# A change to a kernel

A Trainium2 kernel in Tile. Each change is traced through the code before it is run; then its result is given, and at the end why.

## The inputs

From the reference program:

~~~python
D_MODEL = 1024
BATCH = 1
SEQ = 1024
DEPTH = 2
DEC_BATCH = 1
DEC_SEQ = 512
PAST_LEN = 128
N_EVEN = (DEPTH + 1) // 2
N_ODD = DEPTH // 2
BLOCK = 128
ROPE_THETA = 10000.0
EPS = 1e-6
HEAD_DIM = 64
CONV_CH = D_MODEL // 2
CONV_WIDTH = 31
SWA_HEADS = (D_MODEL // 2) // HEAD_DIM
SWA_KV_HEADS = 2
WINDOW = 128
DIFF_HEADS = (D_MODEL // 2) // (2 * HEAD_DIM)
DIFF_WIDTH = DIFF_HEADS * 2 * HEAD_DIM
SSM_INNER = D_MODEL // 2
SSM_HEAD_DIM = 64
SSM_HEADS = SSM_INNER // SSM_HEAD_DIM
SSM_GROUPS = 2
SSM_STATE = 128
SSM_CONV = 5
SSM_CHUNK = 128
SSM_CONV_DIM = SSM_INNER + 2 * SSM_GROUPS * SSM_STATE
EVEN_SPLITS = (2 * CONV_CH, CONV_CH, SWA_HEADS * HEAD_DIM, SWA_KV_HEADS * HEAD_DIM,
               SWA_KV_HEADS * HEAD_DIM, SWA_HEADS * HEAD_DIM)
ODD_SPLITS = (DIFF_WIDTH, DIFF_WIDTH, DIFF_WIDTH, DIFF_WIDTH,
              SSM_INNER, SSM_CONV_DIM, SSM_HEADS, SSM_HEADS)
IN_EVEN = sum(EVEN_SPLITS)
IN_ODD = sum(ODD_SPLITS)
F32 = jnp.float32
~~~

The reference program's inputs, by name, type and shape:

~~~text
x_prompt: float32 [1, 1024, 1024]
x_sample: float32 [1, 512, 1024]
norm_g: float32 [2, 1024]
w_in0: float32 [1, 1024, 2816]
conv_w: float32 [1, 31, 512]
conv_b: float32 [1, 512]
conv_ln_g: float32 [1, 512]
conv_ln_b: float32 [1, 512]
sink: float32 [1, 8]
w_out0: float32 [1, 1024, 1024]
w_in1: float32 [1, 1024, 3600]
lambda_q1: float32 [1, 64]
lambda_k1: float32 [1, 64]
lambda_q2: float32 [1, 64]
lambda_k2: float32 [1, 64]
diff_norm_g: float32 [1, 128]
ssm_conv_w: float32 [1, 5, 1024]
ssm_conv_b: float32 [1, 1024]
dt_bias_f: float32 [1, 8]
dt_bias_b: float32 [1, 8]
a_log_f: float32 [1, 8]
a_log_b: float32 [1, 8]
d_skip: float32 [1, 8]
ssm_norm_g: float32 [1, 512]
w_out1: float32 [1, 1024, 1024]
final_norm_g: float32 [1024]
~~~

## The kernel

This version passes the check below.

~~~python
import math
from contextlib import ExitStack, nullcontext
import numpy as np
import concourse.bass as bass
import concourse.tile as tile
from concourse import mybir
from concourse._compat import with_exitstack
F32 = mybir.dt.float32
F32R = mybir.dt.float32r
AF = mybir.ActivationFunctionType
ALU = mybir.AluOpType
AX = mybir.AxisListType
PSUM = bass.MemoryType.PSUM
DRAM = bass.MemoryType.DRAM
P = 128
DM = 1024
KT = DM // P
CH = 512
EPS = 1e-6
BIG = -1e30
LAM_INIT = 0.8 - 0.6 * math.exp(-0.3 * 1)
PC_G0, PC_G1, PC_GF, PC_CB, PC_LG, PC_LB = 0, 8, 16, 24, 28, 32
PC_CW = 36
PC_SB = PC_CW + 124
PC_SW = PC_SB + 8
PC_DG = PC_SW + 40
PC_SG = PC_DG + 1
PC_DTB = PC_SG + 4
PC_AL = PC_DTB + 1
NPRM = PC_AL + 1
RW_SINK, RW_DS, RW_LAM = 0, 8, 16
NROW = 16 + 256
PHASES = {
    "A1": (dict(cs=2, a=2, xs=1, fir=3, y6=5), dict(pjx=4, msx=1)),
    "A2": (dict(raw=2, k4=3, v2=1, ct=9, ss=1, v4=1, m2=3, pT=3, pr=8, q6=2), dict(pjx=1, s1=3, trx=1)),
    "B1a": (dict(ct=5, ss=1, m2=4, a=3, y6=2), dict(pjx=5)),
    "B1b": (dict(rk=2, lk=4, cs=2, p4=4, x3=2, bc=2, xd=2, y=2, t=1, nx=4, pb=1, yc=2, zt=1), dict(sg=1, msx=2, trx=1)),
    "B2": (dict(k4=4, v2=1, v4=1, q6=2, raw=2, pr=4, m2=2, pT=2, ss=1, ct=2), dict(s1=4, msx=1)),
    "O1": (dict(m2=4, ct=8, ss=1), dict(pjx=5)),
}
SHARED = dict(wr=3, e2=4, bcs=1)
BANKS = dict(pj=1, tr=1, ms=1)
@with_exitstack
def trunk_kernel(ctx, tc, x_p, x_s, xt_p, xt_s, w0, w1, wdt, wo0, wo1, prm_d, row_d, cos_d, sin_d, cst_d, dlt_d, y_p, y_s):
    nc = tc.nc
    V, S, G, T_ = nc.vector, nc.scalar, nc.gpsimd, nc.tensor
    dma = nc.sync.dma_start
    def pool(name, bufs, **kw):
        return ctx.enter_context(tc.tile_pool(name=name, bufs=bufs, **kw))
    cp = pool("cp", 1)
    wp = pool("wp", 3)
    tp = pool("tp", 2)
    xp = pool("xp", 6)
    dp = pool("dp", 1, space=DRAM)
    pp = pool("pp", 1, space=PSUM)
    cnt = [0]
    def nm(s):
        cnt[0] += 1
        return f"{s}_{cnt[0]}"
    ph = {}
    def phase(name):
        if "stack" in ph:
            ph["stack"].close()
        st = ExitStack()
        if name is not None:
            ph["sb"], ph["ps"] = PHASES[name]
            kw = {} if not ph.get("on") else {"reuse_waits": "tile"}
            ph["on"] = True
            ph["sbp"] = {t: st.enter_context(tc.tile_pool(name=f"s{name}_{t}", bufs=1, **kw)) for t in ph["sb"]}
            ph["psp"] = {t: st.enter_context(tc.tile_pool(name=f"p{name}_{t}", bufs=1, space=PSUM, **kw))
                         for t in ph["ps"]}
        ph["stack"] = st
    def sb(tag, shape, dt=F32):
        if tag in SHARED:
            return wp.tile(list(shape), dt, tag=tag, name=nm(tag), bufs=SHARED[tag])
        return ph["sbp"][tag].tile(list(shape), dt, tag=tag, name=nm(tag), bufs=ph["sb"][tag])
    def pm(tag, shape=(P, CH)):
        extra = ph["ps"].get(tag + "x", 0)
        if extra:
            n = ph[tag] = (ph.get(tag, -1) + 1) % (BANKS[tag] + extra)
            if n >= BANKS[tag]:
                tag += "x"
        if tag in BANKS:
            return pp.tile(list(shape), F32, tag=tag, name=nm(tag), bufs=BANKS[tag])
        return ph["psp"][tag].tile(list(shape), F32, tag=tag, name=nm(tag), bufs=ph["ps"][tag])
    def x16():
        return xp.tile([P, KT, CH], F32R, tag="x16", name=nm("x16"))
    def tiny(n, tag, bufs=3):
        return tp.tile([P, n], F32, tag=tag, name=nm(tag), bufs=bufs)
    def const(shape, name, src=None, dt=F32):
        t = cp.tile(list(shape), dt, tag=name, name=name)
        if src is not None:
            dma(out=t, in_=src)
        return t
    def dram(shape, name, dt=F32):
        return dp.tile(list(shape), dt, tag=name, name=name)
    PAIR = (P, 2, CH)
    QUAD = (P, 4, P)
    HEADS = (P, 8, 64)
    prm = const([P, NPRM], "prm")
    cst = const([P, 5, P], "cst")
    ident = cst[:, 0, :]
    m_le, m_gt, m_ge, m_lt = (cst[:, i, :] for i in (1, 2, 3, 4))
    ones = const([P, P], "ones")
    V.memset(ones, 1.0)
    mean_w = const([P, P], "mean_w")
    V.memset(mean_w, 1.0 / 512)
    mhalf = const([P, 12], "mhalf")
    V.memset(mhalf, -0.5)
    SQ = [(x_p, y_p, 0, 2), (x_s, y_s, 2, 1)]
    XT = [xt_p, xt_s]
    CHUNKS = [(0, 0), (0, 1), (1, 0)]
    def xin(g):
        s, c = CHUNKS[g]
        return SQ[s][0].rearrange("(k p) t -> p k t", p=P)[:, :, c * CH:(c + 1) * CH]
    def yout(g):
        s, c = CHUNKS[g]
        return SQ[s][1].rearrange("(k p) t -> p k t", p=P)[:, :, c * CH:(c + 1) * CH]
    def pos(g):
        c = CHUNKS[g][1]
        return slice(c * CH, (c + 1) * CH)
    def tok(g):
        return slice(g * CH, (g + 1) * CH)
    TT = 3 * CH
    NBT = TT // P
    R = NBT * 8
    x1d = dram([P, KT, TT], "x1d")
    x2d = dram([P, KT, TT], "x2d")
    catd = [dram([P, KT, TT], f"cat{i}d") for i in range(2)]
    qd = [dram([4, P, TT], f"q{i}d") for i in range(2)]
    kd = [dram([1 if i == 0 else 4, P, TT], f"k{i}d") for i in range(2)]
    vd = [dram([1 if i == 0 else 4, P, NBT, P], f"v{i}d") for i in range(2)]
    gd = [dram([P, 4, TT], f"g{i}d") for i in range(4)]
    xbd = dram([P, NBT, 768], "xbd")
    bcd = dram([P, 4, TT], "bcd")
    pvd = dram([P, NBT, CH], "pvd")
    acd = dram([2, 3, R, P], "acd")
    nld = dram([2, NBT * 2, 12, P], "nld")
    def rstd_of(ssq, n, scale, eps=None):
        v = tiny(12, "v")
        if eps is None:
            V.tensor_scalar(out=v[:, 0:n], in0=ssq, scalar1=scale, scalar2=EPS, op0=ALU.mult, op1=ALU.add)
        else:
            V.scalar_tensor_tensor(out=v[:, 0:n], in0=ssq, scalar=scale, in1=eps, op0=ALU.mult, op1=ALU.add)
        r = tiny(12, "r")
        G.tensor_tensor(out=r[:, 0:n], in0=v[:, 0:n], in1=mhalf[:, 0:n], op=ALU.pow)
        return r
    def tok_sum(slabs, n=4, tag="ms"):
        acc = pm(tag, (P, 12))[:, 0:n]
        for t in range(n):
            for i, sl in enumerate(slabs):
                T_.matmul(acc[:, t:t + 1], sl[:, t * P:(t + 1) * P], ones[:, 0:1],
                          start=(i == 0), stop=(i == len(slabs) - 1))
        return acc
    def tok_bcast(r, n=4, copy=True):
        bc = pm("ms", (P, n * P))
        for t in range(n):
            ph["last"] = T_.matmul(bc[:, t * P:(t + 1) * P], r[:, t:t + 1].to_broadcast([P, P]), ident,
                                   start=True, stop=True)
        if not copy:
            return bc
        o = sb("bcs", (P, n * P))
        S.activation(out=o, in_=bc, func=AF.Copy)
        return o
    def split_into(x, xh, xl, eng, g=None):
        if g is None:
            S.activation(out=xh, in_=x, func=AF.Copy)
            eng.tensor_tensor(out=xl, in0=x, in1=xh.bitcast(F32), op=ALU.subtract)
        else:
            S.activation(out=xh, in_=x, func=AF.Copy, scale=g)
            V.scalar_tensor_tensor(out=xl, in0=x, scalar=g, in1=xh.bitcast(F32), op0=ALU.mult, op1=ALU.subtract)
    def scaled(x, gcol, k, bc, n=2):
        for i in range(n):
            V.scalar_tensor_tensor(out=x[:, i, :], in0=x[:, i, :], scalar=prm[:, gcol + k + i:gcol + k + i + 1],
                                   in1=bc, op0=ALU.mult, op1=ALU.mult)
    def wide(tag="y6"):
        return sb(tag, (P, 3, CH)) if tag == "y6" else sb("a", (P, 3, CH + 30))[:, :, 0:CH]
    def tok_load(g):
        sq, c = CHUNKS[g]
        if g:
            slot = xp.tile([P, 4, DM], F32, tag="x16", name=nm("x16"))
        xt = []
        for t in range(4):
            if g:
                xt.append(slot[:, t, :])
            else:
                xt.append(sb("cs", (P, DM)) if t < 2 else
                          sb("a", (P, 3, CH + 30)).rearrange("p g t -> p (g t)")[:, 0:DM])
            dma(out=xt[t], in_=XT[sq][c * CH + t * P:c * CH + (t + 1) * P, :])
        return xt
    def tok_ssq(xt):
        ssq = tiny(12, "ssq")[:, 0:4]
        for t in range(4):
            S.activation(out=xt[t], in_=xt[t], func=AF.Square, accum_out=ssq[:, t:t + 1])
        return ssq
    def x_load(g, ks):
        x, n = [], 3
        for k in range(ks.start, ks.stop, n):
            m = min(n, ks.stop - k)
            t = wide()[:, 0:m, :]
            dma(out=t, in_=xin(g)[:, k:k + m, :])
            x += [(t, k, m)]
        return x
    def norm_first(x, ssq, copy=True):
        bc = tok_bcast(rstd_of(ssq, 4, 1.0 / DM), 4, copy)
        gate_ins.append(ph["last"])
        xh, xl = x16(), x16()
        for t, k, n in x:
            for i in range(n):
                scaled(t[:, i:i + 1, :], PC_G0, k + i, bc, 1)
                split_into(t[:, i, :], xh[:, k + i, :], xl[:, k + i, :], G if (k + i) // 3 == 1 else V)
        return xh, xl
    gate_ins = []
    HK = KT // 2
    def load_w(src, n=P, order=(0, 1), early=False):
        r = {}
        for i in order:
            if early:
                raw = sb("xs", (P, HK, P))
                wh, wl = (sb("fir", (P, HK, P), F32R) for _ in range(2))
            else:
                raw = sb("wr", (P, HK, P))[:, :, 0:n]
                wh, wl = (wp.tile([P, HK, P], F32R, tag=tg, name=nm(tg))[:, :, 0:n] for tg in ("wh", "wl"))
            dma(out=raw, in_=src[:, HK * i:HK * i + HK, :])
            S.activation(out=wh, in_=raw, func=AF.Copy)
            G.tensor_tensor(out=wl, in0=raw, in1=wh.bitcast(F32), op=ALU.subtract)
            r[i] = (wh, wl)
        return r
    def proj(w, x, m=P, ks=tuple(range(KT)), after=None, k0=0):
        xh, xl = x
        acc = pm("pj")[0:m, :]
        for k in ks:
            wh, wl = w[k // HK]
            kk = k % HK
            with nullcontext() if after is None or k < k0 else tc.issue_after(after.ins):
                T_.matmul(acc, wh[:, kk, :], xh[:, k, :], start=(k == ks[0]), stop=False)
                T_.matmul(acc, wh[:, kk, :], xl[:, k, :], start=False, stop=False)
                T_.matmul(acc, wl[:, kk, :], xh[:, k, :], start=False, stop=(k == ks[-1]))
        return acc
    phase("A1")
    s = [tok_ssq(tok_load(0))]
    dma(out=prm, in_=prm_d)
    x = [x_load(0, range(0, 3))]
    dma(out=cst, in_=cst_d[:, 0:5, :])
    wg = load_w(w0[1], order=(0,))
    x[0] += x_load(0, range(3, 8))
    wg.update(load_w(w0[1], order=(1,)))
    wv = load_w(w0[0], order=(0,))
    wv.update(load_w(w0[0], order=(1,), early=True))
    xt = [tok_load(1)]
    x += [x_load(1, range(8))]
    xt += [tok_load(2)]
    s += [tok_ssq(xt[0])]
    xn = [norm_first(x[0], s[0], False), norm_first(x[1], s[1])]
    s += [tok_ssq(xt[1])]
    xn += [norm_first(x_load(2, range(8)), s[2])]
    w_first = wg, wv
    rows = const([P, 16], "rows", row_d[0, 0:16].partition_broadcast(P))
    cs_ = {}
    def load_cs():
        for n, src in (("cos", cos_d), ("sin", sin_d)):
            cs_[n] = sb("cs", (P, 1024))
            dma(out=cs_[n], in_=src)
    cr = const([P, 3, P], "cr", dt=F32R)
    ngt = sb("fir", (P, 2, P))
    dma(out=ngt, in_=cst_d[:, 5:7, :])
    V.tensor_copy(out=cr[:, 0, :], in_=ident)
    V.tensor_copy(out=cr[:, 1:3, :], in_=ngt)
    ident_r, neg_lo, neg_hi = cr[:, 0, :], cr[:, 1, :], cr[:, 2, :]
    cwh = const([P, 4, 32], "cwh")
    V.memset(cwh, 0.0)
    V.tensor_scalar(out=cwh[:, :, 0:31], in0=prm[:, PC_CW:PC_CW + 124].rearrange("p (j t) -> p j t", j=4), scalar1=0.5,
                    scalar2=None, op0=ALU.mult)
    cws = const([P, 4, 16], "cws")
    V.tensor_tensor(out=cws, in0=cwh[:, :, 0::2], in1=cwh[:, :, 1::2], op=ALU.add)
    cb2 = const([P, 4], "cb2")
    V.tensor_scalar(out=cb2, in0=prm[:, PC_CB:PC_CB + 4], scalar1=2.0, scalar2=None, op0=ALU.mult)
    dgs = const([P, 1], "dgs")
    V.tensor_scalar(out=dgs, in0=prm[:, PC_DG:PC_DG + 1], scalar1=1.0 - LAM_INIT, scalar2=None, op0=ALU.mult)
    nsink = const([P, 8], "nsink")
    V.tensor_scalar(out=nsink, in0=rows[:, RW_SINK:RW_SINK + 8], scalar1=-1.0, scalar2=None, op0=ALU.mult)
    acoef = const([40, 1], "acoef")
    S.activation(out=acoef, in_=prm[0:40, PC_AL:PC_AL + 1], func=AF.Exp)
    V.tensor_scalar(out=acoef, in0=acoef, scalar1=-1.0, scalar2=None, op0=ALU.mult)
    lt0 = sb("fir", (P, 2, 2, 64))
    dma(out=lt0.rearrange("p a b d -> p (a b d)"), in_=row_d[0, RW_LAM:RW_LAM + 256].partition_broadcast(P))
    lpr = sb("fir", (P, 2, 64))
    V.tensor_tensor(out=lpr, in0=lt0[:, :, 0, :], in1=lt0[:, :, 1, :], op=ALU.mult)
    ls = const([P, 2], "ls")
    V.tensor_reduce(out=ls, in_=lpr, axis=AX.X, op=ALU.add)
    S.activation(out=ls, in_=ls, func=AF.Exp)
    nlam = const([P, 1], "nlam")
    V.tensor_tensor(out=nlam, in0=ls[:, 1:2], in1=ls[:, 0:1], op=ALU.subtract)
    V.tensor_scalar(out=nlam, in0=nlam, scalar1=-LAM_INIT, scalar2=None, op0=ALU.add)
    rk, lk, cyc = [], [], {"n": -1}
    def load_rk():
        t = sb("p4", (P, 768))[0:35]
        dma(out=t, in_=dlt_d)
        for i in range(4):
            if i < 2:
                r = sb("rk", (35, 8, P), F32R)
                for h in range(2):
                    V.tensor_copy(out=r[:, 4 * h:4 * h + 4, :], in_=t[:, 0:512].rearrange("p (a b) -> p a b", a=4))
                rk.append(r)
            l = sb("lk", (35, 2, P), F32R)
            V.tensor_copy(out=l, in_=t[:, 512:768].rearrange("p (a b) -> p a b", a=2))
            lk.append(l)
    def gate(acc, dst):
        t = sb("e2", (P, CH))
        S.activation(out=t, in_=acc, func=AF.Silu)
        dma(out=dst, in_=t)
    def gate2(acc, dst):
        t = sb("e2", (P, CH))
        S.activation(out=t, in_=acc, func=AF.Tanh, scale=0.5)
        V.scalar_tensor_tensor(out=t, in0=t, scalar=1.0, in1=acc, op0=ALU.add, op1=ALU.mult)
        dma(out=dst, in_=t)
    def rope(acc, scale, g, dst):
        cs = pos(g)
        r, rs = sb("e2", (P, CH)), sb("e2", (P, CH))
        S.activation(out=r, in_=acc, func=AF.Copy, scale=scale)
        for b in range(4):
            o = b ^ 1
            dma(out=rs[32 * b:32 * b + 32, :], in_=r[32 * o:32 * o + 32, :])
        V.tensor_tensor(out=r, in0=r, in1=cs_["cos"][:, cs], op=ALU.mult)
        G.tensor_tensor(out=rs, in0=rs, in1=cs_["sin"][:, cs], op=ALU.mult)
        V.tensor_tensor(out=r, in0=r, in1=rs, op=ALU.add)
        dma(out=dst[:, tok(g)], in_=r)
    def to_tok(src, n=4):
        pt = pm("tr", (P, n, P))
        for t in range(n):
            T_.transpose(pt[:, t, :], src[:, t * P:(t + 1) * P], ident)
        return pt
    def vproj(acc, g, dst):
        vt = sb("e2", (P, CH))
        S.activation(out=vt, in_=acc, func=AF.Copy)
        pt = to_tok(vt)
        vo = sb("e2", QUAD)
        S.activation(out=vo, in_=pt, func=AF.Copy)
        dma(out=dst[:, 4 * g:4 * g + 4, :], in_=vo)
    def each(w, fn):
        for g in range(3):
            fn(proj(w, xn[g]), g)
    def padded(pad):
        a = sb("a", (P, 3, CH + 2 * pad))
        for g, o in ((0, 0), (1, pad + CH), (2, 0), (2, pad + CH)):
            V.memset(a[:, g, o:o + pad], 0.0)
        return a
    def halo(a, pad):
        V.tensor_copy(out=a[:, 0, pad + CH:2 * pad + CH], in_=a[:, 1, pad:2 * pad])
        V.tensor_copy(out=a[:, 1, 0:pad], in_=a[:, 0, CH:CH + pad])
    GO = (2, 0, 1)
    cv, cvs = [], {}
    def glu_units(j):
        st_ = {}
        def one(g):
            if g == 0:
                st_["w"] = (load_w(w0[2 * j + 1]), load_w(w0[2 * j])) if j else w_first
                st_["a"] = padded(15)
            wg, wv = st_["w"]
            th = sb("e2", (P, CH))
            S.activation(out=th, in_=proj(wg, xn[g]), func=AF.Tanh, scale=0.5)
            V.scalar_tensor_tensor(out=st_["a"][:, g, 15:15 + CH], in0=th, scalar=1.0, in1=proj(wv, xn[g], after=gate_ins[g + 1] if j == 0 and g < 2 else None, k0=(2, 4, 0)[g]),
                                   op0=ALU.add, op1=ALU.mult)
        return st_, [lambda g=g: one(g) for g in range(3)]
    def conv_units(j, st_):
        def begin():
            a = st_["a"]
            halo(a, 15)
            xs = sb("xs", (P, 3, 271))
            V.tensor_tensor(out=xs, in0=a[:, :, 0::2], in1=a[:, :, 1::2], op=ALU.add)
            st_["xs"] = xs
            f = [sb("fir", (P, 3, n)) for n in (256, 257, 256)]
            st_["f"] = f
            V.tensor_scalar(out=f[0], in0=a[:, :, 1:512:2], scalar1=cwh[:, j, 0:1],
                            scalar2=prm[:, PC_CB + j:PC_CB + j + 1], op0=ALU.mult, op1=ALU.add)
            V.tensor_scalar(out=f[1], in0=a[:, :, 0:513:2], scalar1=cwh[:, j, 1:2], scalar2=None, op0=ALU.mult)
            V.tensor_scalar(out=f[2], in0=xs[:, :, 0:256], scalar1=cws[:, j, 0:1], scalar2=cb2[:, j:j + 1],
                            op0=ALU.mult, op1=ALU.add)
        def taps(s0, s1):
            a, xs, f = st_["a"], st_["xs"], st_["f"]
            for t in range(s0, s1):
                V.scalar_tensor_tensor(out=f[0], in0=a[:, :, 2 * t + 1:2 * t + 512:2], scalar=cwh[:, j, 2 * t:2 * t + 1],
                                       in1=f[0], op0=ALU.mult, op1=ALU.add)
                if t < 15:
                    V.scalar_tensor_tensor(out=f[1], in0=a[:, :, 2 * t:2 * t + 513:2],
                                           scalar=cwh[:, j, 2 * t + 1:2 * t + 2], in1=f[1], op0=ALU.mult, op1=ALU.add)
                V.scalar_tensor_tensor(out=f[2], in0=xs[:, :, t:t + 256], scalar=cws[:, j, t:t + 1],
                                       in1=f[2], op0=ALU.mult, op1=ALU.add)
        def end():
            f = st_["f"]
            y = sb("y6", (P, 3, CH))
            V.tensor_tensor(out=y[:, :, 1::2], in0=f[0], in1=f[1][:, :, 1:257], op=ALU.add)
            V.tensor_tensor(out=f[0], in0=f[0], in1=f[1][:, :, 0:256], op=ALU.add)
            V.tensor_tensor(out=y[:, :, 0::2], in0=f[2], in1=f[0], op=ALU.subtract)
            cv.append(y)
            if j == 1:
                cvs["s"] = wide()
            if j:
                V.tensor_tensor(out=cvs["s"], in0=cv[0] if j == 1 else cvs["s"], in1=y, op=ALU.add)
        return [begin] + [lambda i=i: taps(i, i + 3) for i in range(1, 16, 3)] + [end]
    def conv_ln():
        sm = cvs["s"]
        for g in GO:
            mu = pm("ms")
            T_.matmul(mu, mean_w, sm[:, g, :], start=True, stop=True)
            for j in range(4):
                y = cv[j][:, g, :]
                V.tensor_tensor(out=y, in0=y, in1=mu, op=ALU.subtract)
                sq = sm[:, g, :] if j == 0 else sb("fir", (P, CH))
                S.activation(out=sq, in_=y, func=AF.Square)
                if j:
                    V.tensor_tensor(out=sm[:, g, :], in0=sm[:, g, :], in1=sq, op=ALU.add)
            bc = tok_bcast(rstd_of(tok_sum([sm[:, g, :]], 4, "tr"), 4, 1.0 / 512), 4, False)
            for j in range(4):
                y = cv[j][:, g, :]
                V.tensor_tensor(out=y, in0=y, in1=bc, op=ALU.mult)
                S.activation(out=y, in_=y, func=AF.Silu, scale=prm[:, PC_LG + j:PC_LG + j + 1],
                             bias=prm[:, PC_LB + j:PC_LB + j + 1])
        for j in range(4):
            dma(out=catd[0][:, j, :], in_=cv[j].rearrange("p g t -> p (g t)"))
    def load_k(src, t0, T):
        kk = []
        for t in range(2):
            lr = slice(64 - 64 * t, 128 - 64 * t)
            raw = sb("raw", (P, T))
            for a in range(2):
                dma(out=raw[64 * a:64 * a + 64], in_=src[64 * t:64 * t + 64, t0:t0 + T])
            kt = sb("k4", (P, T), F32R)
            S.activation(out=kt, in_=raw, func=AF.Copy)
            G.tensor_tensor(out=kt[lr], in0=raw[lr], in1=kt[lr].bitcast(F32), op=ALU.subtract)
            kk.append(kt)
        return kk
    def load_q(n, srcs):
        raw = sb("raw", (P, 2, n))
        for t in range(2):
            for a in range(2):
                srcs(raw[64 * a:64 * a + 64, t], t)
        q = sb("q6", (P, 3, n), F32R)
        S.activation(out=q[:, 0:2], in_=raw, func=AF.Copy)
        for t in range(2):
            hr = slice(64 * t, 64 * t + 64)
            G.tensor_tensor(out=q[hr, 2], in0=raw[hr, t], in1=q[hr, t].bitcast(F32), op=ALU.subtract)
        return q
    def swa_units(s):
        _, _, g0, ncs = SQ[s]
        t0, T = g0 * CH, ncs * CH
        NB = T // P
        st_ = {}
        def start():
            st_["k"] = load_k(kd[0][0], t0, T)
            vt = sb(f"v{NB // 2}", (P, NB, P))
            dma(out=vt, in_=vd[0][0, :, t0 // P:t0 // P + NB, :])
            st_["v"] = vt
        def block(b):
            kk, vtok = st_["k"], st_["v"]
            k0, k1 = max(b - 1, 0), min(b + 2, NB)
            nk = k1 - k0
            tq = slice(t0 + b * P, t0 + (b + 1) * P)
            q = load_q(CH, lambda d, t: dma(out=d.rearrange("p (j t) -> p j t", j=4),
                                            in_=qd[0][:, 64 * t:64 * t + 64, tq].rearrange("j p t -> p j t")))
            q = q.rearrange("p g (j t) -> p g j t", j=4)
            nmx = tiny(8, "nmx")
            oacc = pm("ms", QUAD)
            for g in range(2):
                hr = slice(64 * g, 64 * g + 64)
                hs = slice(4 * g, 4 * g + 4)
                den = tiny(4, "den")
                prs = []
                for j in range(4):
                    o = pm("s1")[:, 0:nk * P]
                    T_.matmul(o, q[:, g, j, :], kk[g][:, k0 * P:k1 * P], start=True, stop=False)
                    T_.matmul(o, q[hr, 2, j, :], kk[g][hr, k0 * P:k1 * P], start=False, stop=False)
                    if k0 < b:
                        T_.matmul(o[:, 0:P], ident_r, neg_lo, start=False, stop=(k1 == b + 1))
                    if k1 > b + 1:
                        T_.matmul(o[:, (nk - 1) * P:nk * P], ident_r, neg_hi, start=False, stop=True)
                    mx = nmx[:, 4 * g + j:4 * g + j + 1]
                    V.tensor_reduce(out=mx, in_=o, axis=AX.X, op=ALU.max, negate=True)
                    V.tensor_tensor(out=mx, in0=mx, in1=nsink[:, 4 * g + j:4 * g + j + 1], op=ALU.min)
                    pr = sb("pr", (P, 384))[:, 0:nk * P]
                    S.activation(out=pr, in_=o, func=AF.Exp, bias=mx, accum_out=den[:, j:j + 1])
                    prs.append(pr)
                es = tiny(4, "es")
                V.tensor_tensor(out=es, in0=nmx[:, hs], in1=rows[:, RW_SINK + 4 * g:RW_SINK + 4 * g + 4], op=ALU.add)
                S.activation(out=es, in_=es, func=AF.Exp)
                V.tensor_tensor(out=den, in0=den, in1=es, op=ALU.add)
                V.reciprocal(out=den, in_=den)
                for j in range(4):
                    G.tensor_scalar(out=prs[j], in0=prs[j], scalar1=den[:, j:j + 1], scalar2=1.0, op0=ALU.mult,
                                    op1=ALU.mult)
                for kb in range(nk):
                    pt = pm("tr", QUAD)
                    for j in range(4):
                        T_.transpose(pt[:, j, :], prs[j][:, kb * P:(kb + 1) * P], ident)
                    pT = sb("pT", QUAD)
                    if kb % 2 == 1:
                        S.activation(out=pT, in_=pt, func=AF.Copy)
                    else:
                        V.tensor_copy(out=pT, in_=pt)
                    T_.matmul(oacc[hr], vtok[:, k0 + kb, hr], pT, start=(kb == 0), stop=(kb == nk - 1))
            ot = sb("m2", QUAD)
            S.activation(out=ot, in_=oacc, func=AF.Copy)
            dma(out=catd[0][:, 4:8, tq], in_=ot)
        return [start] + [lambda b=b: block(b) for b in range(NB)]
    KO = {4: tuple(range(8)), 0: (4, 5, 6, 7, 0, 1, 2, 3)}
    def cat_load(cat, gts, g, gcol=None):
        xh, xl = x16(), x16()
        for k in KO[0 if gcol else 4]:
            t = sb("ct", (P, CH))
            dma(out=t, in_=cat[:, k, tok(g)])
            if k in gts:
                u = sb("ct", (P, CH))
                dma(out=u, in_=gts[k][:, k % 4, tok(g)])
                V.scalar_tensor_tensor(out=t, in0=t, scalar=0.5, in1=u, op0=ALU.mult, op1=ALU.mult)
            gk = None if gcol is None or k < 4 else prm[:, gcol + k - 4:gcol + k - 3]
            split_into(t, xh[:, k, :], xl[:, k, :], V if k % 3 else G, gk)
        return xh, xl
    def out_units(wo, load, res, spill, g, k0):
        st_ = {}
        def begin():
            st_["c"] = load()
        def tile_(j):
            w = load_w(wo[j], P, (0, 1) if k0 else (1, 0))
            rt = sb("e2", (P, CH))
            dma(out=rt, in_=res(g, j))
            V.tensor_tensor(out=rt, in0=proj(w, st_["c"], P, KO[k0]), in1=rt, op=ALU.add)
            dma(out=spill[:, j, tok(g)], in_=rt)
            if j == 0:
                st_["ss"] = sb("ss", (P, CH))
                S.activation(out=st_["ss"], in_=rt, func=AF.Square)
            else:
                sq = sb("m2", (P, CH))
                S.activation(out=sq, in_=rt, func=AF.Square)
                V.tensor_tensor(out=st_["ss"], in0=st_["ss"], in1=sq, op=ALU.add)
        return st_, [begin] + [lambda j=j: tile_(j) for j in range(KT)]
    def out_norm(st_, spill, g, gcol, last):
        bc = tok_bcast(rstd_of(tok_sum([st_["ss"]]), 4, 1.0 / DM))
        if not last:
            xh, xl = x16(), x16()
        for k in range(KT):
            t = sb("ct", (P, CH))
            dma(out=t, in_=spill[:, k, tok(g)])
            V.scalar_tensor_tensor(out=t, in0=t, scalar=prm[:, gcol + k:gcol + k + 1], in1=bc, op0=ALU.mult, op1=ALU.mult)
            if last:
                dma(out=yout(g)[:, k, :], in_=t)
            else:
                split_into(t, xh[:, k, :], xl[:, k, :], V if k % 3 else G)
        if not last:
            xn[g] = (xh, xl)
    def xbc(j):
        w = load_w(w1[j])
        a = padded(2)
        for g in GO:
            S.activation(out=a[:, g, 2:2 + CH], in_=proj(w, xn[g]), func=AF.Copy)
        halo(a, 2)
        acc = sb("y6", (P, 3, CH))
        wc = PC_SW + 5 * j
        V.tensor_scalar(out=acc, in0=a[:, :, 0:CH], scalar1=prm[:, wc:wc + 1],
                        scalar2=prm[:, PC_SB + j:PC_SB + j + 1], op0=ALU.mult, op1=ALU.add)
        for t in range(1, 5):
            V.scalar_tensor_tensor(out=acc, in0=a[:, :, t:t + CH],
                                   scalar=prm[:, wc + t:wc + t + 1], in1=acc, op0=ALU.mult, op1=ALU.add)
        S.activation(out=acc, in_=acc, func=AF.Silu)
        if j >= 4:
            dma(out=bcd[:, j - 4, :], in_=acc.rearrange("p g t -> p (g t)"))
        if j < 6:
            for g in range(3):
                pt = to_tok(acc[:, g, :])
                vo = sb("m2", QUAD)
                S.activation(out=vo, in_=pt, func=AF.Copy)
                dma(out=xbd[:, 4 * g:4 * g + 4, j * P:(j + 1) * P], in_=vo)
    a_t = cp.tile([P, 2, NBT, 8], F32, tag="a_t", name="a_t")
    d_t = cp.tile([P, 2, NBT, 8], F32, tag="d_t", name="d_t")
    ed = cp.tile([P, 2, 3, NBT, 8], F32, tag="ed", name="ed")
    def dtproj():
        wd = load_w(wdt, 40)
        xb, e, u = (sb("a", (P, 3, CH))[0:40] for _ in range(3))
        for g in GO:
            V.tensor_scalar(out=xb[:, g, :], in0=proj(wd, xn[g], 40), scalar1=prm[0:40, PC_DTB:PC_DTB + 1], scalar2=None,
                            op0=ALU.add)
        V.scalar_tensor_tensor(out=e, in0=xb, scalar=-1.0, in1=xb, op0=ALU.mult, op1=ALU.max)
        S.activation(out=e, in_=e, func=AF.Exp, scale=-1.0)
        V.tensor_scalar(out=u, in0=e, scalar1=1.0, scalar2=None, op0=ALU.add)
        V.scalar_tensor_tensor(out=e, in0=u, scalar=-1.0, in1=e, op0=ALU.add, op1=ALU.subtract)
        S.activation(out=u, in_=u, func=AF.Ln)
        V.tensor_tensor(out=u, in0=u, in1=e, op=ALU.subtract)
        V.scalar_tensor_tensor(out=u, in0=xb, scalar=0.0, in1=u, op0=ALU.max, op1=ALU.add)
        V.tensor_scalar(out=e, in0=u, scalar1=acoef, scalar2=None, op0=ALU.mult)
        for g in range(3):
            for src, dst in ((u, d_t), (e, a_t)):
                pt = pm("tr", (P, 4, 40))
                for t in range(4):
                    T_.transpose(pt[:, t, :], src[:, g, t * P:(t + 1) * P], ident[0:40, 0:40])
                for f in range(2):
                    V.tensor_copy(out=dst[:, f, 4 * g:4 * g + 4, :], in_=pt[:, :, 32 * f:32 * f + 8])
        for f, mats in enumerate(((m_le, m_gt, ones), (m_ge, m_lt, ones))):
            pd = pm("tr", (P, 3, NBT, 8))
            for i, m in enumerate(mats):
                T_.matmul(pd[:, i], m, a_t[:, f], start=True, stop=True)
            S.activation(out=ed[:, f], in_=pd, func=AF.Exp)
        V.tensor_tensor(out=ed[:, :, 1], in0=ed[:, :, 1], in1=d_t, op=ALU.mult)
        for f in range(2):
            pc = pm("tr", (P, 2, P))[0:R]
            T_.matmul(pc[:, 0, :], a_t[:, f], m_le if f == 0 else m_ge, start=True, stop=True)
            T_.transpose(pc[:, 1, :], d_t[:, f].rearrange("p b h -> p (b h)"), ident)
            ac = sb("m2", (P, 2, P))[0:R]
            V.tensor_copy(out=ac[:, 0, :], in_=pc[:, 0, :])
            V.tensor_scalar(out=ac[:, 1, :], in0=pc[:, 1, :], scalar1=1e-37, scalar2=None, op0=ALU.max)
            S.activation(out=ac[:, 1, :], in_=ac[:, 1, :], func=AF.Ln)
            V.tensor_tensor(out=ac[:, 1, :], in0=ac[:, 1, :], in1=ac[:, 0, :], op=ALU.subtract)
            pr = sb("a", (P, 2, 3, P), F32R)[0:R]
            for i in range(3):
                V.tensor_copy(out=pr[:, :, i, :], in_=ac)
                if i < 2:
                    V.tensor_tensor(out=ac, in0=ac, in1=pr[:, :, i, :].bitcast(F32), op=ALU.subtract)
            prf = pr.bitcast(F32)
            for i in range(3):
                dma(out=acd[f, i], in_=prf[:, 0, i, :])
                dma(out=nld[f, :, 4 * i:4 * i + 4, :], in_=prf[:, 1, i, :])
    def bch(a):
        return a.unsqueeze(2).to_broadcast([P, 8, 64])
    def ssd_units(s):
        _, _, g0, ncs = SQ[s]
        b0, NB = g0 * 4, ncs * 4
        st_ = {"prev": None}
        def load_x(b):
            t = sb("x3", (P, 768))
            dma(out=t, in_=xbd[:, b0 + b, :])
            return t
        def state(xb, b, f):
            xd = sb("xd", HEADS)
            G.tensor_tensor(out=xd, in0=xb[:, 0:512].rearrange("p (h d) -> p h d", h=8), in1=bch(ed[:, f, 1, b0 + b, :]),
                            op=ALU.mult)
            acc = pm("ms", HEADS)
            for g in range(2):
                T_.matmul(acc[:, 4 * g:4 * g + 4, :], xb[:, 512 + P * g:512 + P * g + P], xd[:, 4 * g:4 * g + 4, :],
                          start=True, stop=True)
            nx = sb("nx", HEADS)
            if st_["prev"] is None:
                V.tensor_copy(out=nx, in_=acc)
            else:
                V.tensor_tensor(out=nx, in0=st_["prev"], in1=bch(ed[:, f, 2, b0 + b, :]), op=ALU.mult)
                V.tensor_tensor(out=nx, in0=nx, in1=acc, op=ALU.add)
            st_["prev"] = nx
        def back(b):
            if b == NB - 1:
                st_["prev"] = None
            state(load_x(b), b, 1)
            dma(out=pvd[:, b0 + b - 1, :], in_=st_["prev"].rearrange("p h d -> p (h d)"))
        def main(b):
            if b == 0:
                st_["prev"] = None
            xb = load_x(b)
            bc = sb("bc", QUAD)
            dma(out=bc, in_=bcd[:, :, (b0 + b) * P:(b0 + b + 1) * P])
            x8 = xb[:, 0:512].rearrange("p (h d) -> p h d", h=8)
            es = []
            for f in range(2):
                c = cyc["n"] = (cyc["n"] + 1) % 4
                sg = pm("sg", (P, 8, P))
                r = rk[c % 2]
                G.dma_start(out=r[32:35], in_=acd[f, :, 8 * (b0 + b):8 * (b0 + b) + 8, :])
                G.dma_start(out=lk[c][0:12], in_=nld[f, 2 * (b0 + b):2 * (b0 + b) + 2].rearrange("a r l -> r a l"))
                for h in range(2):
                    o = sg[:, 4 * h:4 * h + 4, :]
                    T_.matmul(o, lk[c][:, h, :], r[:, 4 * h:4 * h + 4, :], start=True, stop=False)
                    T_.matmul(o, ident_r, (neg_lo if f == 0 else neg_hi).unsqueeze(1).to_broadcast([P, 4, P]),
                              start=False, stop=True)
                e = sb("p4", (P, 8, P))
                S.activation(out=e, in_=sg, func=AF.Exp)
                es.append(e)
            V.tensor_tensor(out=es[0], in0=es[0], in1=es[1], op=ALU.add)
            cb = pm("tr", (P, 2, P))
            for g in range(2):
                T_.matmul(cb[:, g, :], bc[:, g, :], bc[:, 2 + g, :], start=True, stop=True)
            mv = es[0].rearrange("p (g h) l -> p g h l", g=2)
            V.tensor_tensor(out=mv, in0=mv, in1=cb.unsqueeze(2).to_broadcast([P, 2, 4, P]), op=ALU.mult)
            y = sb("y", HEADS)
            G.tensor_tensor(out=y, in0=x8, in1=bch(rows[:, RW_DS:RW_DS + 8]), op=ALU.mult)
            yd = pm("ms", HEADS)
            for h in range(8):
                T_.matmul(yd[:, h, :], es[0][:, h, :], x8[:, h, :], start=True, stop=True)
            V.tensor_tensor(out=y, in0=y, in1=yd, op=ALU.add)
            prevs = [st_["prev"], None]
            if b < NB - 1:
                pb = sb("pb", HEADS)
                dma(out=pb, in_=pvd[:, b0 + b, :].rearrange("p (h d) -> p h d", h=8))
                prevs[1] = pb
            for f in range(2):
                if prevs[f] is None:
                    continue
                yo = pm("ms", HEADS)
                for g in range(2):
                    T_.matmul(yo[:, 4 * g:4 * g + 4, :], bc[:, 2 + g, :], prevs[f][:, 4 * g:4 * g + 4, :],
                              start=True, stop=True)
                t = sb("t", HEADS)
                V.tensor_tensor(out=t, in0=yo, in1=bch(ed[:, f, 0, b0 + b, :]), op=ALU.mult)
                V.tensor_tensor(out=y, in0=y, in1=t, op=ALU.add)
            if b < NB - 1:
                state(xb, b, 0)
            pt = to_tok(y.rearrange("p h d -> p (h d)"))
            ts = slice((b0 + b) * P, (b0 + b + 1) * P)
            z = sb("zt", QUAD)
            dma(out=z, in_=gd[2][:, :, ts])
            yc = sb("yc", QUAD)
            V.tensor_tensor(out=yc, in0=pt, in1=z, op=ALU.mult)
            S.activation(out=z, in_=yc, func=AF.Square)
            bcp = tok_bcast(rstd_of(tok_sum([z[:, j, :] for j in range(4)], 1), 1, 1.0 / 512), 1, False)
            V.tensor_tensor(out=yc, in0=yc, in1=bcp.unsqueeze(1).to_broadcast([P, 4, P]), op=ALU.mult)
            dma(out=catd[1][:, 4:8, ts], in_=yc)
        return [lambda b=b: back(b) for b in range(NB - 1, 0, -1)] + [lambda b=b: main(b) for b in range(NB)]
    def diff_units(s, h, cs=None):
        _, _, g0, ncs = SQ[s]
        t0, T = g0 * CH, ncs * CH
        NB = T // P
        st_ = {}
        def start():
            st_["k"] = load_k(kd[1][h], t0, T)
            vt = sb(f"v{NB // 2}", (P, NB, P))
            dma(out=vt, in_=vd[1][h, :, t0 // P:t0 // P + NB, :])
            st_["v"] = vt
        def block(b):
            kk, vtok = st_["k"], st_["v"]
            if b % 4 == 0:
                st_["q"] = load_q(CH, lambda d, t: dma(out=d, in_=qd[1][h, 64 * t:64 * t + 64,
                                                                         t0 + b * P:t0 + b * P + CH]))
                st_["o"], st_["e"] = sb("m2", (P, CH)), tiny(4, "e4")
            q = st_["q"]
            qs = slice((b % 4) * P, (b % 4 + 1) * P)
            nmx, den = tiny(2, "nmx2"), tiny(4, "den4").rearrange("p (t c) -> p t c", t=2)
            prs = []
            for t in range(2):
                hr = slice(64 * t, 64 * t + 64)
                scs, mx = [], tiny(2, "mx2")
                for kc in range(ncs):
                    ks = slice(kc * CH, (kc + 1) * CH)
                    o = pm("s1")
                    T_.matmul(o, q[:, t, qs], kk[t][:, ks], start=True, stop=False)
                    T_.matmul(o, q[hr, 2, qs], kk[t][hr, ks], start=False, stop=True)
                    V.tensor_reduce(out=mx[:, kc:kc + 1] if ncs > 1 else nmx[:, t:t + 1], in_=o, axis=AX.X, op=ALU.max,
                                    negate=True)
                    scs.append(o)
                if ncs > 1:
                    V.tensor_tensor(out=nmx[:, t:t + 1], in0=mx[:, 0:1], in1=mx[:, 1:2], op=ALU.min)
                pr = sb("pr", (P, ncs, CH))
                for kc in range(ncs):
                    S.activation(out=pr[:, kc, :], in_=scs[kc], func=AF.Exp, bias=nmx[:, t:t + 1],
                                 accum_out=den[:, t, kc:kc + 1])
                prs.append(pr)
            if ncs > 1:
                V.tensor_tensor(out=den[:, :, 0], in0=den[:, :, 0], in1=den[:, :, 1], op=ALU.add)
            den = den[:, :, 0]
            V.tensor_scalar(out=st_["e"][:, b % 4:b % 4 + 1], in0=den[:, 0:1], scalar1=den[:, 0:1], scalar2=EPS,
                            op0=ALU.mult, op1=ALU.mult)
            V.reciprocal(out=den[:, 1:2], in_=den[:, 1:2])
            V.scalar_tensor_tensor(out=den[:, 1:2], in0=den[:, 1:2], scalar=nlam, in1=den[:, 0:1], op0=ALU.mult,
                                   op1=ALU.mult)
            V.scalar_tensor_tensor(out=prs[0], in0=prs[1], scalar=den[:, 1:2], in1=prs[0], op0=ALU.mult, op1=ALU.add)
            oacc = pm("ms", (P, P))
            for kc in range(ncs):
                pt = to_tok(prs[0][:, kc, :])
                pT = sb("pT", QUAD)
                S.activation(out=pT, in_=pt, func=AF.Copy)
                for i in range(4):
                    kt = 4 * kc + i
                    T_.matmul(oacc, vtok[:, kt, :], pT[:, i, :], start=(kt == 0), stop=(kt == NB - 1))
            S.activation(out=st_["o"][:, qs], in_=oacc, func=AF.Copy)
            if b % 4 == 3:
                o = st_["o"]
                g = g0 + b // 4
                sq = sb("m2", (P, CH))
                S.activation(out=sq, in_=o, func=AF.Square)
                bc = tok_bcast(rstd_of(tok_sum([sq]), 4, 1.0 / P, st_["e"]))
                V.scalar_tensor_tensor(out=o, in0=o, scalar=dgs, in1=bc, op0=ALU.mult, op1=ALU.mult)
                dma(out=catd[1][:, h, tok(g)], in_=o)
        return [start] + [lambda b=b: block(b) for b in (range(NB) if cs is None else range(4 * cs, 4 * cs + 4))]
    def merge(a, f):
        na, nf, j = len(a), len(f), 0
        for i, u in enumerate(a):
            u()
            while j < nf and (j + 1) * na <= (i + 1) * nf:
                f[j]()
                j += 1
        for u in f[j:]:
            u()
    def tile_units(i, w, fn, order=(2, 0, 1)):
        st_ = {}
        def one(g):
            if g == order[0]:
                st_["w"] = load_w(w[i])
            fn(proj(st_["w"], xn[g]), g)
        return [lambda g=g: one(g) for g in order]
    N3 = (0, 1, 2)
    def kqv0(i):
        if i == 0:
            return tile_units(8, w0, lambda acc, g: rope(acc, 1.0, g, kd[0][0]), N3)
        if i == 1:
            return tile_units(9, w0, lambda acc, g: vproj(acc, g, vd[0][0]), N3)
        return tile_units(8 + i, w0, lambda acc, g: rope(acc, 0.125, g, qd[0][i - 2]), N3)
    def ag(j):
        return tile_units(18 + j, w0, lambda acc, g: gate2(acc, gd[0][:, j, tok(g)]), N3)
    def bg(j, order=N3):
        return tile_units(14 + j, w0, lambda acc, g: gate2(acc, gd[1][:, j, tok(g)]), order)
    def run(us):
        for u in us:
            u()
    gl = [glu_units(j) for j in range(4)]
    cu = [conv_units(j, gl[j][0]) for j in range(4)]
    run(gl[0][1])
    load_cs()
    q = [kqv0(i) for i in range(6)]
    merge(gl[1][1] + q[0], cu[0])
    merge(gl[2][1] + q[1], cu[1])
    merge(gl[3][1] + q[2], cu[2])
    merge(q[3] + q[4] + q[5], cu[3])
    conv_ln()
    run(ag(0) + ag(1))
    phase("A2")
    res0 = lambda g, j: xin(g)[:, j, :]
    so = [out_units(wo0, lambda g=g: cat_load(catd[0], {k: gd[k // 4] for k in range(8)}, g), res0, x1d, g, 4) for g in range(3)]
    uS, uP = swa_units(1), swa_units(0)
    merge(uS + uP[:2], ag(2) + ag(3) + bg(0) + bg(1) + bg(2, (2,)) + bg(3, (2,)) + so[2][1][:1])
    merge(uP[2:5], bg(2, (0, 1)) + bg(3, (0, 1)))
    merge(uP[5:6], so[2][1][1:])
    out_norm(so[2][0], x1d, 2, PC_G1, False)
    merge(uP[6:], so[0][1][:6])
    run(so[0][1][6:])
    phase("B1a")
    run(so[1][1][:1])
    out_norm(so[0][0], x1d, 0, PC_G1, False)
    run(so[1][1][1:])
    out_norm(so[1][0], x1d, 1, PC_G1, False)
    dtproj()
    for j in range(8):
        xbc(j)
    def kqv1(h):
        return (tile_units(8 + 3 * h, w1, lambda acc, g: rope(acc, 1.0, g, kd[1][h]))
                + tile_units(9 + 3 * h, w1, lambda acc, g: rope(acc, 0.125, g, qd[1][h]))
                + tile_units(10 + 3 * h, w1, lambda acc, g: vproj(acc, g, vd[1][h])))
    def zg(j):
        return tile_units(20 + j, w1, lambda acc, g: gate(acc, gd[2][:, j, tok(g)]))
    def cg(h):
        return tile_units(24 + h, w1, lambda acc, g: gate2(acc, gd[3][:, h, tok(g)]))
    run(zg(0) + zg(1) + zg(2) + zg(3))
    phase("B1b")
    load_cs()
    load_rk()
    sS, sP = ssd_units(1), ssd_units(0)
    units = []
    for i in range(0, 16):
        units += sP[i:i + 1] + (sS[i // 2:i // 2 + 1] if i % 2 == 0 else [])
    fl = kqv1(0) + kqv1(1) + kqv1(2) + kqv1(3)
    merge(units[:11], fl[:6])
    merge(units[11:], fl[6:])
    phase("B2")
    res1 = lambda g, j: x1d[:, j, tok(g)]
    so = [out_units(wo1, lambda g=g: cat_load(catd[1], {k: gd[3] for k in range(4)}, g, PC_SG), res1, x2d, g, 0) for g in range(3)]
    dS, dP = [], []
    for h in range(4):
        dS += diff_units(1, h)
        dP += diff_units(0, h)
    merge(dS, cg(0) + cg(1))
    merge(dP[:18], cg(2) + cg(3))
    merge(dP[18:], so[2][1])
    run(so[0][1][:1])
    run(so[1][1][:1])
    out_norm(so[2][0], x2d, 2, PC_GF, True)
    run(so[0][1][1:])
    phase("O1")
    out_norm(so[0][0], x2d, 0, PC_GF, True)
    run(so[1][1][1:])
    out_norm(so[1][0], x2d, 1, PC_GF, True)
    phase(None)
def _tiles(w, cols):
    n = len(cols) // 128
    a = np.asarray(w)[:, cols].reshape(8, 128, n, 128)
    return np.ascontiguousarray(a.transpose(2, 1, 0, 3))
def _cols(v):
    return np.asarray(v).reshape(-1, 128).T
def _rope_tables():
    inv = (np.float32(1.0) / np.power(np.float32(10000.0), np.arange(0, 64, 2, dtype=np.float32) / np.float32(64)))
    f = np.arange(1024, dtype=np.float32)[:, None] * inv.astype(np.float32)[None, :]
    c, s = np.cos(f.astype(np.float64)).T, np.sin(f.astype(np.float64)).T
    cos = np.concatenate([c, c, c, c], axis=0).astype(np.float32)
    sin = np.concatenate([-s, s, -s, s], axis=0).astype(np.float32)
    return np.ascontiguousarray(cos), np.ascontiguousarray(sin)
def _consts():
    i = np.arange(128)
    r, c = i[:, None], i[None, :]
    big = np.float32(BIG)
    m = [r == c, r <= c, r > c, r >= c, r < c]
    m = [a.astype(np.float32) for a in m]
    m.append(np.where(c < r, big, np.float32(0)))
    m.append(np.where(c > r, big, np.float32(0)))
    return np.ascontiguousarray(np.stack(m, axis=1).astype(np.float32))
def _delta():
    d = np.zeros((35, 6, 128), np.float32)
    for i in range(3):
        for h in range(4):
            d[4 * i + h, h] = 1.0
    d[32:35, 4:6] = 1.0
    return np.ascontiguousarray(d.reshape(35, 768))
def kernel(**inputs):
    import concourse.bacc as _bacc
    from concourse.bass_utils import run_bass_kernel_spmd as _run
    inp = {k: np.asarray(v) for k, v in inputs.items()}
    ar = np.arange
    w_in0, w_in1 = inp["w_in0"][0], inp["w_in1"][0]
    o_ag, o_q, o_k, o_v, o_bg = 1024, 1536, 2048, 2176, 2304
    hp = np.concatenate([np.concatenate([64 * j + ar(64), 64 * (4 + j) + ar(64)]) for j in range(4)])
    c0 = []
    for j in range(4):
        c0 += [128 * j + ar(128), 512 + 128 * j + ar(128)]
    c0 += [o_k + ar(128), o_v + ar(128), o_q + hp, o_bg + hp, o_ag + ar(512)]
    c1 = [2560 + ar(1024)]
    for h in range(4):
        c1 += [512 + 128 * h + ar(128), 128 * h + ar(128), 1024 + 128 * h + ar(128)]
    c1 += [2048 + ar(512), 1536 + ar(512)]
    w_dt = np.zeros((128, 8, 40), np.float32)
    for f in range(2):
        w_dt[:, :, 32 * f:32 * f + 8] = w_in1[:, 3584 + 8 * f:3592 + 8 * f].reshape(8, 128, 8).transpose(1, 0, 2)
    wo0 = inp["w_out0"][0][np.concatenate([ar(512), 512 + hp])]
    wo1 = inp["w_out1"][0]
    prm = np.zeros((128, NPRM), np.float32)
    prm[:, PC_G0:PC_G0 + 8] = _cols(inp["norm_g"][0])
    prm[:, PC_G1:PC_G1 + 8] = _cols(inp["norm_g"][1])
    prm[:, PC_GF:PC_GF + 8] = _cols(inp["final_norm_g"])
    prm[:, PC_CB:PC_CB + 4] = _cols(inp["conv_b"][0])
    prm[:, PC_LG:PC_LG + 4] = _cols(inp["conv_ln_g"][0])
    prm[:, PC_LB:PC_LB + 4] = _cols(inp["conv_ln_b"][0])
    for j in range(4):
        prm[:, PC_CW + 31 * j:PC_CW + 31 * j + 31] = inp["conv_w"][0][:, 128 * j:128 * j + 128].T
    prm[:, PC_SB:PC_SB + 8] = _cols(inp["ssm_conv_b"][0])
    for j in range(8):
        prm[:, PC_SW + 5 * j:PC_SW + 5 * j + 5] = inp["ssm_conv_w"][0][:, 128 * j:128 * j + 128].T
    prm[:, PC_DG] = inp["diff_norm_g"][0]
    prm[:, PC_SG:PC_SG + 4] = _cols(inp["ssm_norm_g"][0])
    prm[0:8, PC_DTB], prm[32:40, PC_DTB] = inp["dt_bias_f"][0], inp["dt_bias_b"][0]
    prm[0:8, PC_AL], prm[32:40, PC_AL] = inp["a_log_f"][0], inp["a_log_b"][0]
    row = np.concatenate([inp["sink"][0], inp["d_skip"][0], inp["lambda_q1"][0], inp["lambda_k1"][0],
                          inp["lambda_q2"][0], inp["lambda_k2"][0]])[None]
    cos, sin = _rope_tables()
    arrays = {
        "in_xp": np.ascontiguousarray(inp["x_prompt"][0].T),
        "in_xs": np.ascontiguousarray(inp["x_sample"][0].T),
        "in_tp": np.ascontiguousarray(inp["x_prompt"][0]),
        "in_ts": np.ascontiguousarray(inp["x_sample"][0]),
        "in_w0": _tiles(w_in0, np.concatenate(c0)),
        "in_w1": _tiles(w_in1, np.concatenate(c1)),
        "in_wdt": w_dt,
        "in_wo0": _tiles(wo0, ar(1024)),
        "in_wo1": _tiles(wo1, ar(1024)),
        "in_prm": prm,
        "in_row": np.ascontiguousarray(row.astype(np.float32)),
        "in_cos": cos,
        "in_sin": sin,
        "in_cst": _consts(),
        "in_dlt": _delta(),
    }
    nc = _bacc.Bacc("TRN2", target_bir_lowering=False, num_devices=1, dynamic_dma_scratch_size=4096)
    args = [nc.dram_tensor(k, v.shape, mybir.dt.from_np(v.dtype), kind="ExternalInput").ap() for k, v in arrays.items()]
    for k, n in (("out_p", 1024), ("out_s", 512)):
        args.append(nc.dram_tensor(k, (1024, n), F32, kind="ExternalOutput").ap())
    with tile.TileContext(nc, schedule_with_timeline_sim=True) as tc:
        trunk_kernel(tc, *args)
    r = _run(nc, [arrays], core_ids=[0]).results[0]
    return (np.ascontiguousarray(r["out_p"].T)[None], np.ascontiguousarray(r["out_s"].T)[None])
~~~

## The check

Each version is built for the chip and then run in the instruction-level simulator with its race detector on. The run must end, and the outputs must be finite and agree with the reference within bounds. A version can fail by a data race, a semaphore race, a deadlock, NaN or inf, wrong values, a read of memory that it has not written, or a refusal by the build. The simulator fills memory that was never written with NaN and refuses most reads of bytes that still belong to an earlier tile. Tile gives a tile its slot at its first write; tiles of one tag take their slots in the order in which the code first writes them, while other ready work may be reordered; a deadlock over slots is found when the kernel is built.

## Change 1, to the kernel above

~~~diff
--- before.py
+++ after.py
@@ -820,10 +820,11 @@
     so = [out_units(wo0, lambda g=g: cat_load(catd[0], {k: gd[k // 4] for k in range(8)}, g), res0, x1d, g, 4) for g in range(3)]
     uS, uP = swa_units(1), swa_units(0)
     merge(uS + uP[:2], ag(2) + ag(3) + bg(0) + bg(1) + bg(2, (2,)) + bg(3, (2,)) + so[2][1][:1])
-    merge(uP[2:5], bg(2, (0, 1)) + bg(3, (0, 1)))
-    merge(uP[5:6], so[2][1][1:])
+    merge(uP[2:4], bg(2, (0, 1)) + bg(3, (0, 1)))
+    so[0][1][0]()
+    merge(uP[4:6], so[2][1][1:])
     out_norm(so[2][0], x1d, 2, PC_G1, False)
-    merge(uP[6:], so[0][1][:6])
+    merge(uP[6:], so[0][1][1:6])
     run(so[0][1][6:])
     phase("B1a")
     run(so[1][1][:1])
~~~

### Trace

1. The diff, hunk by hunk.
- `merge(uP[2:5], ...)` becomes `merge(uP[2:4], ...)`: one SWA unit leaves this merge. It touches, among others, the tags raw, q6, s1, tr, pr, pT and m2, and the DRAM tile `catd[0]`.
- `so[0][1][0]()` is new here: the `begin` of `out_units` for g=0, that is `cat_load(catd[0], ..., 0)`. It takes two `x16` slots and `ct` tiles, and reads `catd[0]`, `gd[0]` and `gd[1]`.
- `merge(uP[5:6], so[2][1][1:])` becomes `merge(uP[4:6], ...)`.
- `so[0][1][:6]` becomes `so[0][1][1:6]`, so `begin` is not run twice.

2. Unit count. `swa_units` returns `[start] + [lambda b=b: block(b) for b in range(NB)]`. For s=0, NB = 1024/128 = 8, so uP[0] is `start` and uP[i] is block i-1. The first merge takes uP[:2] (start, block 0), the next uP[2:4] (blocks 1, 2), then uP[4:6] (blocks 3, 4), then uP[6:] (blocks 5 to 7). All nine units run once. For `so[0][1]`, index 0 runs early, 1 to 5 in the last merge, and 6 to 8 in the `run`. No unit is lost or repeated.

3. Does the earlier `cat_load` find room in `x16`? The pool has 6 slots, filled by `xn[0]`, `xn[1]` and `xn[2]`. The last units before `so[2][1][:1]` in the first merge are `bg(2, (2,))` and `bg(3, (2,))`, the last readers of the old `xn[2]`, so its two slots go to the g=2 concatenation. `bg(2, (0, 1)) + bg(3, (0, 1))` are the last readers of `xn[0]` and `xn[1]`. `merge` finishes all of `f`, so these are written before the new call. Four slots then come free: two for `cat_load(0)`, two for `out_norm(so[2][0], ...)`. The later `so[1]` load can take the g=2 concatenation's slots. No cycle of slots appears.

4. Can the nine `ct` slots block? Each k uses one or two `ct` tiles, and `split_into` reads the result at once into `xh`, `xl`. No `ct` tile is held until a later unit, so they recycle.

5. Are the gates written before the moved read? `gts[k][:, k % 4, tok(g)]` reads `gd[0]` for k below 4 and `gd[1]` for k 4 to 7, at tokens 0 to 511. `ag(0)` to `ag(3)` and `bg(0)`, `bg(1)` came earlier with all g. `bg(2)` and `bg(3)` for g=0 are in the merge just finished. Closed.

6. Is `catd[0]` written for all of tokens 0 to 511? For k=0 to 3, `conv_ln` wrote `catd[0][:, j, :]` whole in phase A1. For k=4 to 7 the only writer is `dma(out=catd[0][:, 4:8, tq], in_=ot)` in `block(b)`, with `tq = slice(t0 + b * P, t0 + (b + 1) * P)` and t0 = 0. Block 0 gives 0:128, block 1 gives 128:256, block 2 gives 256:384, and block 3 gives 384:512.

The moved read is `dma(out=t, in_=cat[:, k, tok(g)])`, which covers 0:512. By step 2, block 3 is uP[4], which is written after the new call. `uS` writes only tokens 1024 and above. So columns 384 to 511 of rows k=4 to 7 have no writer before this read in the code's order.

7. Could scheduling rescue it? Tile tracks the accesses in traced order, so the later write by block 3 is a write after the read and is made to wait for it. The read cannot be moved behind its data. The pair is also ordered, so this is not a race.

8. What comes back? `catd[0]` is a DRAM tile in `dp`, the kernel's only DRAM pool, which stays open to the end, and no earlier tile's data stands there. By the check's rule, never-written bytes are filled with NaN. If nothing refuses them on the way, the DMA carries them to the `ct` tile, `scalar_tensor_tensor` multiplies them by the gate, and ACT writes NaN into `xh`. `proj(w, st_["c"], P, KO[k0])` would then spread it into columns 384 to 511 of `rt`, into `x1d` and so into the residual and the output.

9. Weighing. Slots, gates and unit counts close. The one fault is certain on every schedule: the g=0 concatenation is loaded before block 3 fills its last 128 tokens. The cause is a read of bytes not yet written. The rule fills unwritten bytes with NaN, so the expected symptom is NaN, with a reported unwritten read as the second possibility.

Verdict before the run: it produces NaN or inf (chance of passing: 2 in 100).

### Result

The version produced NaN or inf.

~~~text
NonfiniteError: cat0d_82 has 16384 nan elements, 25%
~~~

## Trying a fix

Step 6 found the fault. `cat0d_82` is `catd[0]`. Each `cat_load` read of it spans 128 partitions by 512 tokens, 65536 elements. The 128 columns that block 3 had not yet written are 128 * 128 = 16384, the reported 25%. The repair must put `uP[4]` before `so[0][1][0]()`.

~~~diff
--- before.py
+++ after.py
@@ -821,7 +821,7 @@
     uS, uP = swa_units(1), swa_units(0)
     merge(uS + uP[:2], ag(2) + ag(3) + bg(0) + bg(1) + bg(2, (2,)) + bg(3, (2,)) + so[2][1][:1])
-    merge(uP[2:4], bg(2, (0, 1)) + bg(3, (0, 1)))
+    merge(uP[2:5], bg(2, (0, 1)) + bg(3, (0, 1)))
     so[0][1][0]()
-    merge(uP[4:6], so[2][1][1:])
+    merge(uP[5:6], so[2][1][1:])
     out_norm(so[2][0], x1d, 2, PC_G1, False)
     merge(uP[6:], so[0][1][1:6])
~~~

Blocks 0 to 3 now write tokens 0 to 511 before the early load, and `uP[5:6]` avoids running block 3 twice. The load stays ahead of the g=2 output tiles. The remaining risk is slots: the two `x16` tiles follow the last readers of `xn[0]`, `out_norm` can take the pair of `xn[1]`, and `ct` tiles recycle within the load. No cycle appears, so a pass is likely. Chance of passing: 93 in 100.

The patched version passed the check.

The run confirms that block 3 ahead of the early load closes the fault, and that the patched order meets no slot deadlock; the patched version was not run on a chip. The patch cures the fault and keeps the hoisted `so[0][1][0]()`. It gives up the change's regrouping: block 3 returns to the merge with `bg(2, (0, 1)) + bg(3, (0, 1))`, leaving only block 4 merged with `so[2][1][1:]`.

## Why change 1 failed

The rule that decides it: Tile builds its dependences from the order in which the code writes the accesses, so a read written before its producer does not wait for it. The check's text supplies the symptom, since it fills never-written memory with NaN.

Before the change, `uP[:2]` in the first merge wrote block 0 and `merge(uP[2:5], ...)` wrote blocks 1 to 3, all before `so[0][1]` began, so every part of tokens 0 to 511 had a producer for the load to wait for.

A chip would be harmed, by the code's own order: the load takes whatever DRAM held before, and block 3's result never reaches the concatenation. Not run.

The trace in hindsight. The forecast was right. Step 6 decided it: "block 3 is uP[4], which is written after the new call". Step 7's conclusion that the read is ordered before block 3's write fits a NaN report instead of a race report. Step 9 left open NaN or "a reported unwritten read"; the result settles it as NaN, though reported on the DRAM tile itself, so the spread through `xh`, `rt` and `x1d` in step 8 is not shown by this run. The failing version was built and reached the simulator, and a deadlock over slots is found when the kernel is built, so the slots of steps 3 and 4 suffice there, as they do in the patched version.

To carry over. When a load unit is hoisted above units that fill its DRAM source, map list indices to blocks, counting any leading `start` unit, and check that every token range the load reads has been written earlier in code order.
